# A change to a kernel

A Trainium2 kernel in raw Bass. Each change is traced through the code before it is run; then its result is given, and at the end why.

## The inputs

From the reference program:

~~~python
D_MODEL = 2048
BATCH = 1
SEQ = 256
DEPTH = 1
DEC_BATCH = 8
DEC_SEQ = 4
PAST_LEN = 1024
PAGE_SIZE = 128
MIX_WIDTH = D_MODEL
A_WIDTH = MIX_WIDTH // 2
A_GROUPS = 8
A_CH = A_WIDTH // A_GROUPS
A_CHUNK = 128
B_WIDTH = MIX_WIDTH - A_WIDTH
B_HEADS = 8
B_HEAD_DIM = B_WIDTH // B_HEADS
B_KV_HEADS = 2
B_GQA = B_HEADS // B_KV_HEADS
IDX_HEADS = 16
IDX_DIM = 64
TOPK_MAX = 256
Q_BLOCK = 128
REL_BUCKETS = 32
REL_MAX_DIST = 128
MEM_LEN = 256
MEM_HEADS = 4
MEM_HEAD_DIM = 128
MEM_WIDTH = MEM_HEADS * MEM_HEAD_DIM
N_GROUPS = 4
EXPERTS_PER_GROUP = 4
N_EXPERTS = N_GROUPS * EXPERTS_PER_GROUP
TOP_K_IN_GROUP = 2
EXPERT_FF = 512
EPS = 1e-6
IN_SIZES = (A_WIDTH, A_WIDTH, B_HEADS * B_HEAD_DIM, B_KV_HEADS * B_HEAD_DIM, B_KV_HEADS * B_HEAD_DIM, IDX_HEADS * IDX_DIM, IDX_DIM, IDX_HEADS)
IN_COLS = 2 * A_WIDTH + B_HEADS * B_HEAD_DIM + 2 * B_KV_HEADS * B_HEAD_DIM + IDX_HEADS * IDX_DIM + IDX_DIM + IDX_HEADS
kernel_name = 'hymba_gmlp_dsa_hmoe_decode_step'
~~~

The reference program's inputs, by name, type and shape:

~~~text
x_prompt: float32 [1, 256, 2048]
x_sample: float32 [8, 4, 2048]
cache_k: float32 [1, 80, 128, 2, 128]
cache_v: float32 [1, 80, 128, 2, 128]
cache_idx_k: float32 [1, 80, 128, 64]
cache_mem_k: float32 [1, 8, 256, 4, 128]
cache_mem_v: float32 [1, 8, 256, 4, 128]
page_table: int32 [8, 8]
mem_prompt: float32 [1, 256, 2048]
norm_mix: float32 [1, 2048]
w_in: float32 [1, 2048, 4688]
a_vnorm: float32 [1, 8, 128]
a_ws: float32 [1, 8, 128, 128]
a_b: float32 [1, 8, 128]
b_qnorm: float32 [1, 128]
b_knorm: float32 [1, 128]
rel_bias: float32 [32, 8]
w_out: float32 [1, 2048, 2048]
norm_mem: float32 [1, 2048]
mem_wq: float32 [1, 2048, 512]
mem_wk: float32 [1, 2048, 512]
mem_wv: float32 [1, 2048, 512]
mem_qnorm: float32 [1, 128]
mem_knorm: float32 [1, 128]
mem_wo: float32 [1, 512, 2048]
norm_ffn: float32 [1, 2048]
w_group: float32 [1, 2048, 4]
b_group: float32 [1, 4]
w_router: float32 [1, 2048, 16]
b_router: float32 [1, 16]
w_gate: float32 [1, 16, 2048, 512]
w_up: float32 [1, 16, 2048, 512]
w_down: float32 [1, 16, 512, 2048]
~~~

## The kernel

This version passes the check below. Parts that the changes do not touch are left out, as marked.

~~~python
import numpy as np
import concourse.bass as bass
from concourse import mybir
from contextlib import ExitStack
F32 = mybir.dt.float32
I32 = mybir.dt.int32
U32 = mybir.dt.uint32
ALU = mybir.AluOpType
ACT = mybir.ActivationFunctionType
AX = mybir.AxisListType
D = 2048
T = 256
NB, NS = 8, 4
R = NB * NS
NT = T + R
# ... lines 16 to 19 left out
NKEY = PAST + NS
# ... lines 21 to 37 left out
ROWS = (128, 128, R)
# ... lines 39 to 41 left out
for _name, _w in (("ident", 128), ("tril", 128), ("rank", 128), ("ones", 128), ("causal", 128),
# ... lines 43 to 54 left out
def shape_constants():
# ... lines 56 to 60 left out
    put("ident", (p == f).astype(np.float32))
# ... lines 62 to 93 left out
def decode_step(nc, consts, buckets, x_prompt, x_sample, cache_k, cache_v, cache_idx_k, cache_mem_k,
# ... lines 95 to 99 left out
    with ctx:
# ... lines 101 to 108 left out
        MSLOT = 4096
# ... lines 110 to 118 left out
        stageM = early(4096)
        vn_ = early(2048)
        vn = vn_.rearrange("p (t c) -> p t c", t=2)
        vnS = early(256).rearrange("p (c d) -> p c d", c=2)
        qT_ = early(2048)
        qT = qT_.rearrange("p (h t) -> p h t", h=8)
        qiT_ = early(2048)
        qiT = qiT_.rearrange("p (h t) -> p h t", h=8)
# ... lines 127 to 133 left out
        X = sb("X", 6144)
        hx = X[:, :].rearrange("p (t d) -> p t d", t=3)
        Kt = X[:, 0:2048]
# ... lines 137 to 142 left out
        stageK = nT_[:, 0:4096]
# ... lines 144 to 148 left out
        XN = XNN[:, 0:4400]
# ... lines 150 to 155 left out
        PB = XN[:, 0:2 * NKEY].rearrange("p (b k) -> p b k", b=2)
# ... lines 157 to 164 left out
        nine = sb("nine", MSLOT)
        mv = nine[:, 0:1024]
# ... lines 167 to 185 left out
        ident = cc("ident")
        PS = ctx.enter_context(nc.psum_tensor("PS", [128, 8, 512], F32))
# ... lines 188 to 191 left out
        def S(name):
            if name not in sems:
                sems[name] = ctx.enter_context(nc.semaphore(name))
            return sems[name]
# ... lines 196 to 203 left out
        ITEM_OF = {(k, c): n for n, (k, c, _) in enumerate(ITEMS)}
        NITEM = len(ITEMS)
        N_OUT, N_MQ = ITEM_OF["out", 0], ITEM_OF["mq", 0]
        GROUPS = {("in", 7): 3, ("in", 8): 3, ("in", 6): 2, ("in", 4): 3, ("in", 5): 3,
                  ("in", 0): 3, ("in", 1): 3, ("mk", 0): 2}
        AFTER = {n: ([("item", n - 1)] if ITEMS[n - 1][:2] in GROUPS else []) for n in range(1, N_OUT)}
# ... lines 210 to 214 left out
        AFTER[N_OUT - 1] += [("item", N_OUT - 1)]
# ... lines 216 to 230 left out
        AFTER[N_OUT - 1] = [("probs", 15), ("first_keys", 0), ("item", N_OUT - 2), ("first_keys", 1), ("value", 15), ("item", N_OUT - 1)]
# ... lines 232 to 234 left out
        STEP_GROUPS = dict(index_weights=1, spatial_weights=3, spatial=5, memory_rows=8, bias_tables=3,
                           pair=2, new=1, keys=1, raw=2, weigh=0, fold=1, score=0, probs=1, value=1, stores=0, first_keys=0)
        def strip_bank(n):
            return 2 if 8 <= n < N_OUT else 3 * (n % 2) + 2
        def groups_through(step):
            count = 0
            for n in range(N_OUT):
                steps = [("fold", n - 1)] * (n - 1 in FOLDED)
                steps += [what for kt in range(KT) for what in INSIDE.get((n, kt), [])]
                for what in AFTER[n]:
                    steps += [("fold", N_OUT - 1), what] if what == ("item", N_OUT - 1) else [what]
                for what in steps:
                    if what[0] == "item":
                        count += GROUPS[ITEMS[what[1]][:2]]
                    else:
                        count += STEP_GROUPS[what if isinstance(what, str) else what[0]]
                    if what == step:
                        return count
            return count + 1
        UNITS = [(t, h, 128 * (t + 1)) for t in range(2) for h in range(8)]
        W80 = XN[:, 0:80 * KT].rearrange("p (k n) -> p k n", k=KT)
        RELU = XN[:, 0:1024].rearrange("p (b k) -> p b k", b=2)
        RELS = XN[:, 2048:2048 + 2 * PAST].rearrange("p (j k) -> p j k", j=2)
        RELN = small[:, 320:336]
        wiS = small[0:R, 0:64]
        wiM = small[:, 64:96]
        xss, xrs = small[:, 160:163], small[:, 163:166]
        gain_rows, rs_diag, ones_row = SQ[0:64, 0:128], SQ[:, 128:128 + NT], SQ[:, 416:544]
        h_rs, h_rs2, h_x, h_t = (small[:, 352 + 34 * i:386 + 34 * i] for i in range(4))
        q_rs, q_x, q_t = vS[:, 0:136], natS[:, 120:256], SQ[:, 864:1000]
        q_sq = SQ[:, 0:3 * NT].rearrange("p (b t) -> p b t", b=3)
        gsum, gx, gt, grs = (small[:, 96 + 16 * i:112 + 16 * i] for i in range(4))
        st_max, st_neg, st_sum, st_inv = (small[:, 168 + 4 * i:172 + 4 * i] for i in range(4))
        rx, rt = small[:, 190:193], small[:, 193:196]
        PN = sb("PN", 64)
        relR, relX = relS[:, 0:8], relS[:, 8:40]
        abS = abP[:, 8:10]
        memX = stageM.rearrange("p (t d) -> p t d", t=2)
        idxP = stageM.rearrange("p (b r x) -> p b r x", b=8, r=4)
        kiTc = Kt.rearrange("p (b k) -> p b k", b=4)
# ... lines 275 to 286 stand in the diff
        QZv = QZ[:, :].rearrange("p (b c x) -> p b c x", b=8, c=2)
        MQZv = MQZ[:, :].rearrange("p (b h x) -> p b h x", b=8, h=4)
        PSF = PS[:, :, :].rearrange("p b n -> p (b n)")
        mvv = mv[:, :].rearrange("p (t c) -> p t c", t=2)
        mkTv = mkT[:, :].rearrange("p (h k) -> p h k", h=4)
        mqTv = mqT.rearrange("p (h t) -> p h t", h=4)
        SQv = SQ[:, :].rearrange("p (u k) -> p u k", u=4)
        UB = XN[:, 0:1024].rearrange("p (u k) -> p u k", u=4)
        PTU = XN[:, 3584:4096].rearrange("p (u c k) -> p u c k", u=2, c=2)
        PTU_m = X[:, 5632:6144].rearrange("p (u c k) -> p u c k", u=2, c=2)
        def mem_raw(b):
            return stageM[:, 1024 * b:1024 * b + 1024] if b < 4 else ring[:, 5 * MSLOT + 1024 * (b - 4):5 * MSLOT + 1024 * (b - 3)]
        def mem_keys(b):
            x = XN[:, 1024 * b:1024 * b + 1024] if b < 4 else C_[:, 1024 * (b - 4):1024 * (b - 3)] if b < 6 else \
                XNN[:, 5424:6448] if b == 6 else X[:, 4608:5632]
            return x.rearrange("p (h k) -> p h k", h=4)
        def mem_values(b):
            return mem_raw(b).rearrange("p (r c) -> p r c", r=2)
        PBm = XN[:, 0:256]
        PTm = XN[:, 256:512].rearrange("p (r k) -> p r k", r=2)
        m_rows = XN[:, 1024:2048]
        KEYCUT = ((0, 512), (512, 1024), (1024, NKEY))
        AXX = AX.X
        WHERE = (3, 4, 5, 2, 0, 1)
        ring_at = [ring[:, MSLOT * i:MSLOT * (i + 1)] for i in WHERE] + [XNN[:, 2352:2352 + MSLOT], NC[:, D:D + MSLOT]]
        ring_at.insert(4, nine[:, :])
        NRING = len(ring_at)
# ... lines 314 to 407 left out
        def _(sp):
            for t in range(2):
                sp.dma_start(hx[:, t, :], x_prompt[0, t * 128:(t + 1) * 128, :]).then_inc(S(f"x_in{t}"), 16)
            sp.dma_start(hx[0:R, 2, :], x_sample.rearrange("b s d -> (b s) d")).then_inc(S("x_in2"), 16)
# ... lines 412 to 451 left out
            sp.wait_ge(S("route_ready"), 1)
            nov = sp.value_load(ids_nov, min_val=0, max_val=NOVF)
            sp.wait_ge(S("moe_free"), FREED)
            with sp.Fori(0, NOVF) as b:
                with sp.If(b < nov):
                    e = sp.value_load(ids[0:1, bass.ds(b + 91, 1)], min_val=0, max_val=NEXP - 1)
                    for i, (wv, part) in enumerate(LOTS):
                        sp.wait_ge(S("moe_free"), b * NL + (FREED - NL + i + 1))
                        sp.dma_start(ring_at[SPARE[i]], lot_of(wv, e, part)).then_inc(S(f"moe_in{SPARE[i]}"), 16)
            for n, (t, x) in enumerate(LAST):
                sp.wait_ge(S("y_ready"), n + 1)
                y, row = (y_prompt, t * 128) if t < 2 else (y_sample, 0)
                sp.dma_start(bass.AP(y.tensor, row * D + 512 * x, [[D, ROWS[t]], [1024, 2], [1, 512]]),
                             hx[0:ROWS[t], t, :].rearrange("p (h x c) -> p h x c", h=2, x=2)[:, :, x, :])\
                    .then_inc(S("y_stored"), 16)
            sp.wait_ge(S("y_stored"), 16 * len(LAST))
        @block.gpsimd
        def _(pool):
            pool.wait_ge(S("gidx_ready"), 1)
            pool.wait_ge(S("misc_ready"), groups_through("memory_rows"))
            ik = cache_idx_k[0].rearrange("n (i r) d -> (n i) (r d)", r=8)
            ck = cache_k[0].rearrange("n (i r) c d -> (n i) (r c d)", r=8)
            cv = cache_v[0].rearrange("n (i r) c d -> (n i) (r c d)", r=8)
            def gather(out, table, b, done):
                nc.gpsimd.indirect_dma_start(out, None, table, bass.IndirectOffsetOnAxis(ap=gidx[:, b:b + 1], axis=0))\
                    .then_inc(S(done), 16)
            for b in range(8):
# ... lines 479 to 498 stand in the diff
            half = KT // 2 * NT
            pool.dma_start(hT1_[:, half:], xts[:, half:]).then_inc(S("xT_in"), 16)
            pool.wait_ge(S("s_o"), 8)
            pool.dma_start(hT1_[:, 0:half], xts[:, 0:half]).then_inc(S("xT_in"), 16)
            for b in range(8):
                pool.dma_start(mem_raw(b), cache_mem_k[0, b].rearrange("(p r) h d -> p (r h d)", p=128))\
                    .then_inc(S(f"mk_in{b // 2}"), 16)
            for b in range(8):
                pool.wait_ge(S("mk_turned"), 2 * b + 2)
                pool.dma_start(mem_raw(b), cache_mem_v[0, b].rearrange("(p r) h d -> p (r h d)", p=128))\
                    .then_inc(S("mv_in"), 16)
            for t in range(3):
                pool.wait_ge(S("row_out"), 4 * t + 4)
                pool.dma_start(nsc[t * 128:t * 128 + ROWS[t], :], hx[0:ROWS[t], t, :]).then_inc(S("n_out"), 16)
            pool.wait_ge(S("n_out"), 48)
            pool.wait_ge(S("tab_ready"), 1)
            pool.wait_ge(S("r_ready"), 1)
            def block_rows(b, buf, done):
                nc.gpsimd.indirect_dma_start(xg[:, buf, :], None, nsc.rearrange("t (h d) -> (t h) d", h=2),
                                             bass.IndirectOffsetOnAxis(ap=tabS[:, b:b + 1], axis=0),
                                             bounds_check=2 * NT - 1, oob_is_err=False).then_inc(S(done), 16)
            for b in range(NBK):
                if b == 1:
                    pool.wait_ge(S("xg_in0"), 16)
                if b >= 2:
                    pool.wait_ge(S("xt_ready"), b - 1)
                block_rows(b, b % 2, f"xg_in{b % 2}")
# ... lines 526 to 532 left out
        def _(pe):
            mm, tr = nc.tensor.matmul, nc.tensor.transpose
# ... lines 535 to 537 left out
            def first_rows():
                for t in range(3):
                    pe.wait_ge(S(f"x_in{t}"), 16)
                    for q in range(4):
# ... lines 542 to 546 left out
                        for i in range(4):
                            k = 4 * q + i
                            last = tr(PS[:, g % 8, 128 * i:128 * i + ROWS[t]], hx[0:ROWS[t], t, 128 * k:128 * k + 128],
                                      ident[0:ROWS[t], 0:ROWS[t]])
                        last.then_inc(S("xr_ready"), 1)
                    if t == 0:
                        pe.wait_ge(S("gain_in"), 64)
                        tr(PS[:, 7, 0:64], gain_rows, ident[0:64, 0:64]).then_inc(S("gain_t"), 1)
# ... lines 555 to 567 left out
            def products(n):
# ... lines 569 to 571 left out
                if 2 <= n < N_OUT:
# ... lines 573 to 575 left out
                for q in range(4):
# ... lines 577 to 595 left out
                    if q == 0 and 8 < n < N_OUT:
# ... lines 597 to 601 left out
                    if q == 0 and n < N_OUT and n - 1 in FOLDED:
# ... lines 603 to 605 left out
            def fold(n):
# ... lines 607 to 609 left out
                if n == 0:
                    for t in range(3):
                        last = tr(bank[0:ROWS[t], width * t:width * t + width], spart[0:width, t * 128:t * 128 + ROWS[t]],
                                  ident[0:width, 0:width])
# ... lines 614 to 626 left out
            def item_transposes(n):
# ... lines 628 to 632 left out
                if key == ("in", 6):
                    bank = group()
                    for h in range(2):
                        for t in range(2):
                            last = tr(bank[:, h * 256 + t * 128:h * 256 + t * 128 + 128],
                                      nat[:, b, t, h * 128:h * 128 + 128], ident)
                    done(last)
                else:
                    for t in range(2):
                        bank = group()
                        for j in range(4):
                            last = tr(bank[:, j * 128:j * 128 + 128], nat[:, b, t, j * 128:j * 128 + 128], ident)
                        done(last)
                if key[0] != "mk":
                    bank = group()
                    done(tr(bank[:, 0:128], natS[:, b * 128:b * 128 + 128], ident))
            def index_weights():
                item_out(pe, 0)
                bank = group()
                for half in range(2):
                    last = mm(bank[64 * half:64 * half + 64, 0:R], wiS, ident[0:R, 0:R], start=True, stop=True)
# ... lines 654 to 674 left out
            def index_keys(b):
                pe.wait_ge(S("idx_in"), 16 * 8)
                bank = group()
                for i in range(4):
                    last = tr(bank[:, i * 128:i * 128 + 128], idxP[:, b, i, :], ident)
# ... lines 680 to 689 left out
            def index_weigh(j):
# ... lines 691 to 694 left out
                for i, (a, z) in enumerate(KEYCUT):
                    rhs = RELS[:, j % 2, a:z] if i < 2 else RELN[:, NS * j:NS * j + NS]
                    last = mm(PS[32 * i:32 * i + R, i, 0:z - a], Wz[:, j * 32:j * 32 + 32], rhs, start=j == 0, stop=j == 3)
                last.then_inc(S("idx_sum"), 1)
            inside = dict(pair=index_pair, new=index_new, keys=index_keys, raw=index_raw, weigh=index_weigh, item=item_transposes)
            def own_score(u):
                t, h, nk = UNITS[u]
                if u == 0:
                    pe.wait_ge(S("misc_free"), groups_through(("item", 5)))
                if u >= 2:
                    pe.wait_ge(S("own_added"), u - 1)
                mm(PS[:, 5, 256 * (u % 2):256 * (u % 2) + nk], qT[:, h, t * 128:t * 128 + 128], kT[:, h // 4, 0:nk],
                   start=True, stop=True).then_inc(S("unit_s"), 1)
            def own_probs(u):
                nk = UNITS[u][2]
                pe.wait_ge(S("unit_normed"), u + 1)
                bank = group()
                for c in range(nk // 128):
                    last = tr(bank[:, c * 128:c * 128 + 128], UB[:, u % 4, c * 128:c * 128 + 128], ident)
                done(last)
            def own_value(u):
                t, h, nk = UNITS[u]
                pe.wait_ge(S("misc_free"), groups_through(("probs", u)))
                bank = group()
                for c in range(nk // 128):
                    last = mm(bank[:, 0:128], vP[:, c, h // 4 * 128:h // 4 * 128 + 128], PTU[:, u % 2, c, :],
                              start=c == 0, stop=c == nk // 128 - 1)
# ... lines 722 to 732 stand in the diff
                        last.then_inc(S("kt_ready"), 1)
            inside.update(score=own_score, probs=own_probs, value=own_value, stores=lambda n: None, first_keys=first_keys)
            def spatial_weights():
                pe.wait_ge(S("ws_masked"), 1)
                pe.wait_ge(S("sblk_ready"), 1)
                for half in range(2):
                    bank = group()
                    for i in range(4):
                        last = tr(bank[:, i * 128:i * 128 + 128], wsN[:, 4 * half + i, :], ident)
                    done(last)
                bank = group()
                for c in range(2):
                    last = tr(bank[:, c * 128:c * 128 + 128], SBLKn[:, c * 128:c * 128 + 128], ident)
                done(last)
            def spatial(_):
                item_normed(pe, ITEM_OF["in", 3])
                pe.wait_ge(S("misc_free"), misc[0])
                for pair in range(4):
                    bank = group()
                    for i in range(2):
                        g = 2 * pair + i
                        last = mm(bank[:, i * 256:i * 256 + 256], wsT[:, g, :], vn[:, :, g * 128:g * 128 + 128],
                                  start=True, stop=True)
                    done(last)
                bank = group()
                for c in range(2):
                    last = mm(bank[:, c * 128:c * 128 + 128], SBLK[:, c * 128:c * 128 + 128], vnS[:, c, :],
                              start=True, stop=True)
                done(last)
            def memory_rows():
                for t in range(2):
                    pe.wait_ge(S(f"mem_in{t}"), 16)
                    for q in range(4):
                        bank = group()
                        for i in range(4):
                            last = tr(bank[:, 128 * i:128 * i + 128], memX[:, t, 4 * q + i:D:KT], ident)
                        done(last)
            def bias_tables():
                pe.wait_ge(S("bkt_in"), 16)
                pe.wait_ge(S("rel_ready"), 1)
                bank = group()
                mm(bank[0:8, 0:384], relR[0:32, :], bkt[0:32, NKEY:NKEY + 384], start=True, stop=True)
                done(mm(bank[0:R, 384:388], relX, bkt[:, 1024:NKEY], start=True, stop=True))
                for i in range(2):
                    done(mm(group()[0:R, :], relX, bkt[:, 512 * i:512 * i + 512], start=True, stop=True))
            inside["spatial"] = spatial
            pe.wait_ge(S("ident_in"), 16)
            first_rows()
            steps = dict(index_weights=index_weights, spatial_weights=spatial_weights, memory_rows=memory_rows, bias_tables=bias_tables)
# ... lines 782 to 791 stand in the diff
                        inside[what[0]](what[1])
            pe.wait_ge(S("misc_free"), misc[0])
            pe.wait_ge(S("acc_out"), N_OUT)
            groups = [0]
            def kgroup():
# ... lines 797 to 823 stand in the diff
                            last = mm(PS[32 * (b % 4):32 * (b % 4) + 32, 3 * x + i, 0:z - a], QZv[:, b, c, :], keys,
                                      start=c == 0, stop=False)
                last.then_inc(S("s_qk"), 1)
                if x == 0:
                    pe.wait_ge(S("topkS"), 1)
                for i, (a, z) in enumerate(KEYCUT):
                    for d in four:
                        last = mm(PS[32 * (d % 4):32 * (d % 4) + 32, 3 * x + i, 0:z - a], cc("pick", 64)[:, 32 * d:32 * d + 32],
# ... lines 832 to 848 stand in the diff
                        rows = 32 * b
                        probs, v = (PTs[:, x, r * 128 + rows:r * 128 + rows + 32], values(4 * x + b)[:, 256 * r:256 * r + 256]) \
                            if r < 8 else (PTs[0:R, x, 1024 + rows:1024 + rows + 32], vS[0:R, :])
                        last = mm(PS[rows:rows + 32, x, 0:256], probs, v, start=r == 0, stop=r == 8)
                last.then_inc(S("s_o"), 4)
            for x in range(2):
                pe.wait_ge(S("s_o_sb"), x + 1)
                bank = kgroup()
# ... lines 857 to 863 stand in the diff
                for k in range(4):
                    kt = 4 * q + k
                    last = mm(PS[:, j, 0:NT], slot(m)[:, k, 128 * j:128 * j + 128], src[:, kt, :],
                              start=kt == 0, stop=kt == width * 4 - 1)
                return last
            def next_slot():
                m = ring_n[0]
                pe.wait_ge(S(f"ring_in{m % NSLOT}"), 16 * (m // NSLOT))
            for c in range(4):
                for q in range(4):
                    next_slot()
                    for j in range(4):
                        if c and q == 0:
                            pe.wait_ge(S("h_add"), 4 * (c - 1) + j + 1)
                        last = turned(N_OUT + c, q, j, None, mixT)
                        if q == 3 and j < 3:
                            last.then_inc(S("h_sum"), 1)
                    last.then_inc(S("ring_free"), 1)
                    ring_n[0] += 1
            def mem_key_transposes(b, r):
                if b % 2 == 0 and r == 0:
                    pe.wait_ge(S(f"mk_in{b // 2}"), 32)
                g = 2 * b + r
                if g >= 2:
                    pe.wait_ge(S("mk_laid"), g - 1)
                for h in range(4):
                    last = tr(PS[:, 6 + g % 2, h * 128:h * 128 + 128],
                              mem_raw(b)[:, 512 * r + h * 128:512 * r + h * 128 + 128], ident)
                last.then_inc(S("mk_turned"), 1)
            def query_sums(h):
# ... lines 894 to 897 left out
                mm(PS[:, 4, 8 + R * h:8 + R * h + R], cc("ones"), q_sq[:, h % 3, T:NT], start=True, stop=True)\
                    .then_inc(S("q_sums"), 1)
            pe.wait_ge(S("h_add"), 16)
            for q in range(4):
                next_slot()
                pe.wait_ge(S("h_laid"), 4 * q + 4)
                for h in range(4):
# ... lines 905 to 912 left out
                    if (q, h) == (1, 2):
# ... lines 914 to 918 left out
                        mm(PS[:, 5, 2:2 + R], cc("ones"), sq_sum[:, T:NT], start=True, stop=False)
                        mm(PS[:, 5, 2:2 + R], cc("ones"), sq_tmp[:, T:NT], start=False, stop=True).then_inc(S("h_sums"), 1)
# ... lines 921 to 939 left out
            def mem_sample_probs():
                pe.wait_ge(S("m_probs"), 1)
                for r in range(2):
                    last = tr(PS[:, 7, r * 128:r * 128 + 128], PBm[:, r * 128:r * 128 + 128], ident)
# ... lines 944 to 953 left out
            def mem_sample_turn():
                for z in range(2):
                    pe.wait_ge(S("m_o_laid"), z + 1)
                    for h in range(4):
                        last = tr(PS[:, 7 - z, 128 * h:128 * h + 128], m_rows[:, 512 * z + 128 * h:512 * z + 128 * h + 128], ident)
                    last.then_inc(S("m_turned"), 1)
            for u in range(len(UNITS_M) + 4):
# ... lines 961 to 976 left out
                if 0 <= v < len(UNITS_M):
# ... lines 978 to 980 left out
                    for c in range(2):
                        last = tr(PS[:, 2 + v % 2, c * 128:c * 128 + 128], SQv[:, v % 4, c * 128:c * 128 + 128], ident)
# ... lines 983 to 1031 left out
            def turn_rows(t):
                for q in range(4):
# ... lines 1034 to 1036 left out
                    for i in range(4):
                        last = tr(PS[0:ROWS[t], q, 128 * i:128 * i + 128], hT2[:, 4 * q + i, t * 128:t * 128 + ROWS[t]], ident)
# ... lines 1039 to 1055 left out
            def keep_clock(n):
                for i in range(n):
                    mm(PS[:, 6, :], ident, cst[:, 128:640], start=True, stop=True)
# ... lines 1059 to 1063 left out
            def rows_t(k):
                for i in range(8):
                    put = tr if i else mm
                    last = put(PS[:, i // 4, (i % 4) * 128:(i % 4) * 128 + 128], xg[:, k, i:D // 2:8], ident)
# ... lines 1068 to 1080 left out
            def combine_step(k, s):
                if s == 0:
                    if k < NFULL - 1:
                        pe.wait_ge(S("y_out_psum"), k + 1)
                    elif k == BSTAR:
# ... lines 1086 to 1160 left out
            def hidden_t(bank=3):
                for f in range(4):
                    put = tr if f else mm
# ... lines 1164 to 1280 left out
        def _(act):
# ... lines 1282 to 1284 left out
            act.dma_start(ident, consts[:, 0:128]).then_inc(S("ident_in"), 16)
# ... lines 1286 to 1307 left out
            def evacuate(n):
# ... lines 1309 to 1328 left out
                elif kind == "mv":
# ... lines 1330 to 1334 left out
            def folded(n):
# ... lines 1336 to 1338 left out
                if c == 9:
# ... lines 1340 to 1342 left out
                    A(natS[0:R, b * 128:b * 128 + 64], bank[0:R, 160:224], ACT.Copy)
                    last = A(wiS.rearrange("p (h c q) -> p h c q", h=2, c=8),
                             bc(bank[0:R, 224:240].rearrange("p (c h) -> p h c", h=2), 3, [R, 2, 8, 4]),
                             ACT.Copy, scale=1.0 / 32)
                else:
                    if (kind, c) == ("in", 6):
                        for h in range(2):
                            A(vS[0:R, h * 128:h * 128 + 128], bank[64 + 32 * h:96 + 32 * h, 0:128], ACT.Copy)
                    last = A(natS[:, b * 128:b * 128 + 128], bank[:, 0:128], ACT.Gelu if kind == "in" and c < 4 else ACT.Copy)
                gave(last)
            def item_layout(n):
# ... lines 1354 to 1375 left out
                elif c in (4, 5):
# ... lines 1377 to 1380 left out
            def index_weights():
                gave(A(wiM, take()[:, 0:R], ACT.Copy))
# ... lines 1383 to 1416 left out
            inside.update(score=own_score, probs=own_probs, value=own_value, stores=lambda n: store_item(n), first_keys=lambda b: None)
# ... lines 1418 to 1436 left out
            def store_item(n):
# ... lines 1438 to 1442 left out
                pairs = {("in", 9): lambda: [(o_ki[0, 0].rearrange("(t p) d -> p t d", p=128), nat[:, b, :, 0:64]),
                                             (o_kis[0].rearrange("b s d -> (b s) d"), natS[0:R, b * 128:b * 128 + 64])],
                         ("in", 6): lambda: [(o_k[0, 0].rearrange("(t p) h d -> p t (h d)", p=128), nat[:, b, :, 0:256]),
                                             (o_v[0, 0].rearrange("(t p) h d -> p t (h d)", p=128), vP),
                                             (o_vs[0].rearrange("b s h d -> (b s) (h d)"), vS[0:R, :])] +
# ... lines 1448 to 1470 left out
            def bias_tables():
                bank = take()
                own(A(TOEP[0:8, :], bank[0:8, 0:384], ACT.Copy))
                A(biasSm[0:R, 1024:NKEY], bank[0:R, 384:388], ACT.Copy).then_inc(S("misc_free"), 1)
                for i in range(2):
                    gave(A(biasSm[0:R, 0:PAST].rearrange("p (r x) -> p x r", r=8)[:, 64 * i:64 * i + 64, :],
                           take()[0:R, :].rearrange("p (x r) -> p x r", r=8), ACT.Copy))
                act.dma_start(toep[:, :, 0:384], bc(TOEP[0:8, :], 1, [8, 128, 384])).then_inc(S("toep_out"), 16)
            act.dma_start(qcol, mem_qnorm[0].rearrange("(d o) -> d o", o=1)).then_inc(S("gh_in"), 16)
            for i, g in ((0, b_qnorm), (1, b_knorm), (3, mem_knorm)):
                act.dma_start(gh[:, 128 * i:128 * i + 128], bass.AP(g.tensor, 0, [[0, 128], [1, 128]])).then_inc(S("gh_in"), 16)
            act.dma_start(gav[:, :], bass.AP(a_vnorm.tensor, 0, [[0, 128], [1, 1024]])).then_inc(S("gh_in"), 16)
            for j in range(4):
                act.dma_start(gavS[32 * j:32 * j + 32, :].rearrange("p (c d) -> p c d", c=2),
                              bass.AP(a_vnorm.tensor, 128 * j, [[0, 32], [512, 2], [1, 128]])).then_inc(S("gh_in"), 16)
            for c in range(2):
                for j in range(4):
                    act.dma_start(abS[32 * j:32 * j + 32, c:c + 1],
                                  bass.AP(a_b.tensor, 512 * c + 128 * j, [[0, 8], [1, 4], [1, 1]])).then_inc(S("ws_in"), 16)
                    act.dma_start(wsS[32 * j:32 * j + 32, 4 * c:4 * c + 4],
                                  bass.AP(a_ws.tensor, (4 * c + j) * 128 * 128, [[0, 8], [128, 4], [1, 4]])).then_inc(S("ws_in"), 16)
            act.dma_start(abP[:, 0:8], a_b[0].rearrange("g t -> t g"), allow_slow_non_contiguous=True).then_inc(S("ws_in"), 16)
            steps = dict(index_weights=index_weights, spatial_weights=spatial_weights, memory_rows=memory_rows, bias_tables=bias_tables)
            inside["spatial"] = spatial
            for n in range(N_OUT):
                if n - 1 in FOLDED:
                    folded(n - 1)
                for kt in range(KT):
                    for what, i in INSIDE.get((n, kt), []):
                        inside[what](i)
                evacuate(n)
# ... lines 1502 to 1507 stand in the diff
                        inside[what[0]](what[1])
                if n == 7:
                    store_item(7)
                if n == 10:
                    store_item(8)
                if n == 6:
                    act.wait_ge(S("toep_out"), 16)
                    act.dma_start(biasT, bass.AP(toep.tensor, 127, [[384, 128], [128 * 385, 8], [1, 256]])).then_inc(S("biasT_in"), 16)
                if n == 0:
                    act.dma_start(bkt, buckets).then_inc(S("bkt_in"), 16)
# ... lines 1518 to 1529 stand in the diff
                    A(PB[:, 0, :], PSF[:, 0:NKEY], ACT.Exp, bias=st_neg[:, 0:1], accum_out=st_sum[:, 0:1])\
                        .then_inc(S("s_exp"), 1)
            g = 32
            for x in range(2):
                if x:
                    act.wait_ge(S("s_max"), 2)
                    A(PB[:, 1, :], PSF[:, 1536:1536 + NKEY], ACT.Exp, bias=st_neg[:, 1:2], accum_out=st_sum[:, 1:2])\
                        .then_inc(S("s_exp"), 1)
                for part in range(3):
                    act.wait_ge(S("kt_ready"), g + 1)
                    if part < 2:
                        A(PTs[:, x, part * 512:part * 512 + 512], PS[:, 6 + g % 2, :], ACT.Copy).then_inc(S("kt_free"), 1)
                    else:
                        A(PTs[0:R, x, 1024:1152], PS[0:R, 6 + g % 2, 0:128], ACT.Copy).then_inc(S("kt_free"), 1)
                    g += 1
            for x in range(2):
                act.wait_ge(S("s_o"), 4 * (x + 1))
                A(SQ[:, 256 * x:256 * x + 256], PS[:, x, 0:256], ACT.Copy).then_inc(S("s_o_sb"), 1)
            for x in range(2):
                act.wait_ge(S("kt_ready"), g + 1)
                for c in range(2):
                    last = A(mixT[:, 8 + 4 * c:12 + 4 * c, T + 16 * x:T + 16 * x + 16].rearrange("p h (b q) -> p h b q", b=4),
                             PS[:, 6 + g % 2, 128 * c:128 * c + 128].rearrange("p (b h q) -> p h b q", b=4, h=8)[:, 4 * c:4 * c + 4],
                             ACT.Copy)
                last.then_inc(S("kt_free"), 1)
                g += 1
# ... lines 1556 to 1640 left out
            for p in range(NEXP):
# ... lines 1642 to 1645 left out
                elif p == PSTAR:
# ... lines 1647 to 1675 left out
        def _(dve):
# ... lines 1677 to 1689 left out
            def first_rows():
# ... lines 1691 to 1698 left out
                own(STT(nT_[0:R, D:2 * D], hx[0:R, 2, :], 1.0, hx[0:R, 2, :], ALU.mult, ALU.mult, accum_out=xss[0:R, 2:3]))
# ... lines 1700 to 1704 left out
                for t in range(3):
                    last = TS(rs_diag[0:ROWS[t], t * 128:t * 128 + ROWS[t]], ident[0:ROWS[t], 0:ROWS[t]], xrs[0:ROWS[t], t:t + 1],
# ... lines 1707 to 1722 left out
            def groups(ap):
# ... lines 1724 to 1726 left out
            def norm_item(n):
# ... lines 1728 to 1736 left out
                elif kind == "mk":
                    x = nat[:, b, :, :].rearrange("p t (g d) -> p (t g) d", d=128)
                    group_norm(x, 0, 8, bc(gh[:, 384:512], 1, [128, 8, 128])).then_inc(S("normed"), 1)
                elif c == 6:
# ... lines 1741 to 1745 left out
                elif c in (2, 3):
# ... lines 1747 to 1804 left out
            bestS = top8[0:R, 8:16]
# ... lines 1806 to 1813 left out
            for i in range(2):
                own(V.tensor_copy(workS[0:R, 512 * i:512 * i + 512], PS[32 * i:32 * i + R, i, :]))
            TT(workS[0:R, PAST:NKEY], PS[64:64 + R, 2, 0:NS], cc("newcausal", R), ALU.add).then_inc(S("scoreS"), 1)
            dve.wait_ge(S("scoreS"), 1)
            rounds = TOPK_S // 8
            def some_rounds(k):
                nonlocal rounds
                k = min(k, rounds)
                top_rounds(workS[0:R, :], bestS, k)
# ... lines 1823 to 1837 left out
                own(TT(buf, buf, workP[:, t, 0:nk], ALU.add))
                V.tensor_reduce(st_neg[:, u % 4:u % 4 + 1], buf, AXX, ALU.max, negate=True).then_inc(S("unit_max"), 1)
                dve.wait_ge(S("unit_exp"), u + 1)
                own(V.reciprocal(st_inv[:, u % 4:u % 4 + 1], st_sum[:, u % 4:u % 4 + 1]))
                TS(buf, buf, st_inv[:, u % 4:u % 4 + 1], None, ALU.mult).then_inc(S("unit_normed"), 1)
            def first_keys():
                for g in range(8):
                    b, c, half = g // 4, g // 2 % 2, g % 2
                    dve.wait_ge(S("kt_ready"), g + 1)
                    V.tensor_copy(keys_t(b)[:, c, 512 * half:512 * half + 512], PS[:, g % 2, :]).then_inc(S("kt_laid"), 1)
            between = {7: (8,), 11: (9,), 15: (10, 11)}
            for u in range(16):
                own_unit(u)
                for n in between.get(u, ()):
                    if n == N_OUT - 1:
                        first_keys()
                    norm_item(n)
                if u not in between:
                    some_rounds(1)
            some_rounds(rounds)
            own(TS(maskS[:, 0:PAST].rearrange("p (r x) -> p x r", r=8),
                   workS[0:R, 0:PAST].rearrange("p (x r) -> p x r", r=8), TAKEN, -BIG, ALU.not_equal, ALU.mult))
            own(TS(maskS[:, PAST:NKEY], workS[0:R, PAST:NKEY], TAKEN, -BIG, ALU.not_equal, ALU.mult))
            TT(maskS[:, PAST:NKEY], maskS[:, PAST:NKEY], cc("newcausal", R), ALU.add).then_inc(S("topkS"), 1)
            item_normed(dve, N_OUT - 1)
            V.memset(routeW, 0.0).then_inc(S("routew_zero"), 1)
            def lay_keys(b):
# ... lines 1865 to 1872 stand in the diff
                V.tensor_reduce(st_neg[:, x:x + 1], PSF[:, 1536 * x:1536 * x + NKEY], AXX, ALU.max, negate=True).then_inc(S("s_max"), 1)
            def sample_probs(x):
                dve.wait_ge(S("s_exp"), x + 1)
                own(V.reciprocal(st_inv[:, x:x + 1], st_sum[:, x:x + 1]))
# ... lines 1877 to 1884 stand in the diff
            sample_probs(0)
            lay_keys(6)
            lay_keys(7)
            sample_max(1)
            sample_probs(1)
            def add_squares(h, k, stage):
                if k == 0:
                    own(TT(sq_sum, h, h, ALU.mult))
                elif k < KT - 2:
                    own(TT(sq_tmp, h, h, ALU.mult))
                    own(TT(sq_sum, sq_sum, sq_tmp, ALU.add))
                elif k == KT - 2:
                    own(TT(sq_tmp, h, h, ALU.mult))
                    TT(sq_sum, sq_sum, sq_tmp, ALU.add).then_inc(S("h_squares"), 1)
                else:
                    dve.wait_ge(S("h_squares"), 2 * stage + 1)
                    TT(sq_tmp, h, h, ALU.mult).then_inc(S("h_squares"), 1)
            dve.wait_ge(S("xT_in"), 32)
            for k in range(KT):
                if k % 4 < 3:
                    dve.wait_ge(S("h_sum"), k // 4 * 3 + k % 4 + 1)
                else:
                    dve.wait_ge(S("ring_free"), 4 * (N_OUT + k // 4 + 1))
                TT(hT1[:, k, :], hT1[:, k, :], PS[:, k % 4, 0:NT], ALU.add).then_inc(S("h_add"), 1)
                dve.wait_ge(S("h_add"), k + 1)
                add_squares(hT1[:, k, :], k, 0)
            own(V.memset(MQZ, 0.0))
# ... lines 1912 to 1917 left out
            def by_row(out, x, rs):
                own(TT(out[:, 0:8].rearrange("p (t h) -> p t h", t=2), x[:, 0:8].rearrange("p (t h) -> p t h", t=2),
                       bc(rs[:, 0:2], 2, [128, 2, 4]), ALU.mult))
                own(TT(out[:, 8:136].rearrange("p (h r) -> p h r", h=4), x[:, 8:136].rearrange("p (h r) -> p h r", h=4),
                       bc(rs[:, 2:34], 1, [128, 4, R]), ALU.mult))
# ... lines 1923 to 1996 left out
            chosen(AS[0:R, 2:3, :], slice(2, 3), R, 1.0, ALU.is_le).then_inc(S("picked"), 1)
# ... lines 1998 to 2068 left out
            def add_rows(s, banks=6):
# ... lines 2070 to 2073 left out
                for x in range(2):
                    out = hx[0:R, 2, :].rearrange("p (h x c) -> p h x c", h=2, x=2)[:, :, x, :]
# ... lines 2076 to 2118 left out
            for p in range(NEXP):
# ... lines 2120 to 2130 left out
                elif p == PSTAR:
# ... lines 2132 to 2152 left out
            with dve.Fori(0, NOVF) as b:
                with dve.If(b < nov):
# ... lines 2155 to 2163 left out
                    for s in range(NCOMB_OV):
# ... lines 2165 to 2167 left out
                        else:
                            out = hx[0:R, 2, :].rearrange("p (h x c) -> p h x c", h=2, x=2)[:, :, s - 4, :]
# ... lines 2170 to 2201 left out
~~~

## The check

Each version is built for the chip and then run in the instruction-level simulator with its race detector on. The run must end, and the outputs must be finite and agree with the reference within bounds. A version can fail by a data race, a semaphore race, a deadlock, NaN or inf, wrong values, a read of memory that it has not written, or a refusal by the build. The simulator fills memory that was never written with NaN and refuses most reads of bytes that still belong to an earlier tile.

## Change 1, to the kernel above

~~~diff
--- before.py
+++ after.py
@@ -275,12 +275,13 @@
         wsN = Kt[:, 0:1024].rearrange("p (g s) -> p g s", g=8)
         wsT = Kt[:, 1024:2048].rearrange("p (g s) -> p g s", g=8)
         gidx = ids[:, 0:8]
+        KV_PLACES = (stageM[:, 0:2048], stageM[:, 2048:4096], nine[:, 1024:3072], stageK[:, 0:2048], stageK[:, 2048:4096])
         def staged(b):
-            return (stageM, stageK)[b % 4 // 2][:, 2048 * (b % 2):2048 * (b % 2) + 2048]
+            return KV_PLACES[b % 5]
         def keys_raw(b):
             return staged(b).rearrange("p (r c d) -> p r c d", r=8, c=2)
         def values(b):
-            return staged(b) if b < 4 else (vn_, qT_, qiT_, Kt)[b - 4]
+            return staged(8 + b) if b < 4 else (vn_, staged(12), qT_, qiT_)[b - 4]
         def keys_t(b):
             return (Kt, X[:, 2048:4096], qT_, qiT_)[b % 4].rearrange("p (c k) -> p c k", c=2)
         maskS = biasSm[R:2 * R, :]
@@ -479,20 +480,22 @@
                 gather(stageM[:, 512 * b:512 * b + 512], ik, b, "idx_in")
             pool.wait_ge(S("misc_ready"), groups_through(("raw", 3)))
             pool.dma_start(wsN, a_ws[0].rearrange("g t s -> t g s")).then_inc(S("wsn_in"), 16)
-            for b in range(12):
-                if b == 2:
+            for j in range(13):
+                if j == 3:
                     pool.wait_ge(S("ring_free"), 4 * N_OUT)
-                if b == 6:
+                if j >= 5:
+                    pool.wait_ge(S("kt_ready"), 4 * (j - 4))
+                if j < 8:
+                    gather(staged(j), ck, j, f"k_in{j % 4}" if j < 7 else "idx_in")
+                elif j < 12:
+                    gather(values(j - 8), cv, j - 8, "v_in0")
+                else:
+                    gather(values(5), cv, 5, "v_in1")
+                if j == 7:
                     pool.wait_ge(S("misc_free"), groups_through(("item", N_OUT - 1)))
                     gather(values(4), cv, 4, "v_in1")
-                if b >= 4:
-                    pool.wait_ge(S("kt_ready"), 4 * (b - 3))
-                if b < 8:
-                    gather(staged(b), ck, b, f"k_in{b % 4}")
-                else:
-                    gather(values(b - 8), cv, b - 8, "v_in0")
             pool.wait_ge(S("s_qk"), 2)
-            for b in (5, 6, 7):
+            for b in (6, 7):
                 gather(values(b), cv, b, "v_in1")
             pool.wait_ge(S("s_logits"), 2)
             pool.wait_ge(S("v_in1"), 64)
@@ -722,11 +725,12 @@
                 done(last)
             def first_keys(b):
                 pe.wait_ge(S("acc_out"), N_OUT - 1)
-                pe.wait_ge(S(f"k_in{b}"), 16)
                 for c in range(2):
                     for half in range(2):
                         g = 4 * b + 2 * c + half
-                        if g >= 2:
+                        if g >= 10:
+                            pe.wait_ge(S("kt_free"), g - 9)
+                        elif g >= 2:
                             pe.wait_ge(S("kt_laid"), g - 1)
                         for i in range(4):
                             last = tr(PS[:, g % 2, i * 128:i * 128 + 128], keys_raw(b)[:, 4 * half + i, c, :], ident)
@@ -782,10 +786,14 @@
             for n in range(N_OUT):
                 if n == 1:
                     pe.wait_ge(S("cst_in"), 16)
+                if n == N_OUT - 1:
+                    for b in range(3):
+                        pe.wait_ge(S(f"k_in{b}"), 16)
                 products(n)
                 for what in AFTER[n]:
                     if what == ("item", N_OUT - 1):
                         fold(N_OUT - 1)
+                        first_keys(2)
                     if isinstance(what, str):
                         steps[what]()
                     else:
@@ -797,27 +805,44 @@
                 g = groups[0]
                 groups[0] += 1
                 if g >= 2:
-                    pe.wait_ge(S("kt_free"), 12 + g - 1)
+                    pe.wait_ge(S("kt_free"), 14 + g - 1)
                 return PS[:, 6 + g % 2, :]
             def key_bank(g):
                 if g >= 4:
-                    pe.wait_ge(S(("kt_free", "kt_laid")[g % 2]), (0, 8)[g % 2] + (g - 4) // 2 + 1)
+                    pe.wait_ge(S(("kt_free", "kt_laid")[g % 2]), (4, 8)[g % 2] + (g - 4) // 2 + 1)
                 return PS[:, 4 + g % 4, :]
+            def turn_probs(x):
+                pe.wait_ge(S("s_probs"), x + 1)
+                for g in range(3):
+                    bank = kgroup()
+                    if g < 2:
+                        for i in range(4):
+                            r = 4 * g + i
+                            last = tr(bank[:, i * 128:i * 128 + 128], PB[:, x, 128 * r:128 * r + 128], ident)
+                    else:
+                        last = tr(bank[0:R, 0:128], PN[:, x * 32:x * 32 + 32], ident)
+                    last.then_inc(S("kt_ready"), 1)
             for x in range(2):
                 four = range(4 * x, 4 * x + 4)
-                for b in four[2 if x == 0 else 0:]:
-                    pe.wait_ge(S(f"k_in{b % 4}"), 16 * (x + 1))
+                for b in four[3 if x == 0 else 0:]:
+                    if b < 7:
+                        pe.wait_ge(S(f"k_in{b % 4}"), 16 * (x + 1))
+                    else:
+                        pe.wait_ge(S("idx_in"), 16 * 9)
                     for c in range(2):
                         for half in range(2):
-                            bank = key_bank(4 * (b - 2) + 2 * c + half)
+                            bank = key_bank(4 * (b - 3) + 2 * c + half)
                             for i in range(4):
                                 last = tr(bank[:, i * 128:i * 128 + 128], keys_raw(b)[:, 4 * half + i, c, :], ident)
                             last.then_inc(S("kt_ready"), 1)
-                pe.wait_ge(S("kt_free"), 8 * x + 4)
+                pe.wait_ge(S("kt_free"), 8 * x + 6)
                 pe.wait_ge(S("kt_laid"), 8)
+                if x:
+                    pe.wait_ge(S("kt_laid"), 18)
+                    turn_probs(0)
                 for i, (a, z) in enumerate(KEYCUT):
                     if i == 1:
-                        pe.wait_ge(S("kt_laid"), 8 * x + 12)
+                        pe.wait_ge(S("kt_laid"), 8 * x + 10)
                     for c in range(2):
                         for b in four:
                             keys = keys_t(b)[:, c, a:z] if i < 2 else kTs[:, c * 32 + 4 * b:c * 32 + 4 * b + 4]
@@ -832,17 +857,9 @@
                                   biasSm[0:64, a:z], start=False, stop=True)
                 last.then_inc(S("s_logits"), 1)
             for x in range(2):
-                pe.wait_ge(S("s_probs"), x + 1)
-                for g in range(3):
-                    bank = kgroup()
-                    if g < 2:
-                        for i in range(4):
-                            r = 4 * g + i
-                            last = tr(bank[:, i * 128:i * 128 + 128], PB[:, x, 128 * r:128 * r + 128], ident)
-                    else:
-                        last = tr(bank[0:R, 0:128], PN[:, x * 32:x * 32 + 32], ident)
-                    last.then_inc(S("kt_ready"), 1)
-                pe.wait_ge(S("kt_free"), 12 + groups[0])
+                if x:
+                    turn_probs(1)
+                pe.wait_ge(S("kt_free"), 14 + groups[0])
                 pe.wait_ge(S(f"v_in{x}"), 16 * 4)
                 for r in range(9):
                     for b in range(4):
@@ -857,7 +874,7 @@
                 for c in range(2):
                     last = tr(bank[:, 128 * c:128 * c + 128], SQ[:, 256 * x + 128 * c:256 * x + 128 * c + 128], ident)
                 last.then_inc(S("kt_ready"), 1)
-            pe.wait_ge(S("kt_free"), 12 + groups[0])
+            pe.wait_ge(S("kt_free"), 14 + groups[0])
             pe.nop().then_inc(S("moe_free"), 2)
             def turned(n, q, j, lhs, src, width=4):
                 m = ring_n[0]
@@ -1502,6 +1519,9 @@
                 for what in AFTER[n]:
                     if what == ("item", N_OUT - 1):
                         folded(N_OUT - 1)
+                        for g in range(8, 12):
+                            act.wait_ge(S("kt_ready"), g + 1)
+                            A(keys_t(2)[:, g // 2 % 2, 512 * (g % 2):512 * (g % 2) + 512], PS[:, g % 2, :], ACT.Copy).then_inc(S("kt_free"), 1)
                     if isinstance(what, str):
                         steps[what]()
                     else:
@@ -1518,12 +1538,12 @@
                 if n == 1:
                     store_item(0)
             act.preload_act_table(ACT.Exp)
-            for b in range(2, 8):
+            for b in range(3, 8):
                 if b == 4:
                     act.wait_ge(S("s_qk"), 1)
                 for c in range(2):
-                    g = 4 * (b - 2) + 2 * c
-                    act.wait_ge(S("kt_ready"), 8 + g + 1)
+                    g = 4 * (b - 3) + 2 * c
+                    act.wait_ge(S("kt_ready"), 12 + g + 1)
                     A(keys_t(b)[:, c, 0:512], PS[:, 4 + g % 4, :], ACT.Copy).then_inc(S("kt_free"), 1)
                 if b == 4:
                     act.wait_ge(S("s_max"), 1)
@@ -1865,8 +1885,8 @@
                 if b == 4:
                     dve.wait_ge(S("s_qk"), 1)
                 for c in range(2):
-                    g = 4 * (b - 2) + 2 * c + 1
-                    dve.wait_ge(S("kt_ready"), 8 + g + 1)
+                    g = 4 * (b - 3) + 2 * c + 1
+                    dve.wait_ge(S("kt_ready"), 12 + g + 1)
                     V.tensor_copy(keys_t(b)[:, c, 512:1024], PS[:, 4 + g % 4, :]).then_inc(S("kt_laid"), 1)
             def sample_max(x):
                 dve.wait_ge(S("s_logits"), x + 1)
@@ -1877,8 +1897,7 @@
                 own(TS(PB[:, x, :], PB[:, x, :], st_inv[:, x:x + 1], None, ALU.mult))
                 TT(PN[:, x * 32:x * 32 + 32].rearrange("p (b s) -> p b s", b=8), bc(PB[:, x, PAST:NKEY], 1, [128, 8, 4]),
                    cc("newmask")[:, x * 32:x * 32 + 32].rearrange("p (b s) -> p b s", b=8), ALU.mult).then_inc(S("s_probs"), 1)
-            for b in range(2, 4):
-                lay_keys(b)
+            lay_keys(3)
             sample_max(0)
             lay_keys(4)
             lay_keys(5)
~~~

### Trace

1. Hunks, in order.
- KV_PLACES: five 2048-column places: stageM low and high, `nine[:, 1024:3072]`, stageK low and high. `staged(b)` is modulo 5; values(0..3) are staged(8..11), values(4) is vn_, 5 is staged(12), 6 is qT_, 7 is qiT_.
- Pool: 13 gathers j, waits on ring_free at j==3 and kt_ready from j==5, key 7 signalling idx_in, value 5 moved before `s_qk`.
- PE first_keys: the k_in wait removed; kt_free for g>=10; banks 0 and 1.
- PE item loop: three k_in waits before products(N_OUT-1); first_keys(2) after the last fold.
- PE sample part: kgroup base 14, key_bank base 4, new turn_probs, key numbering b-3, turn_probs(0) moved ahead of the x=1 logits.
- PE value loop and later wait: base 14.
- ACT: four copies into keys_t(2) (qT_), kt_free; loop starts at 3.
- DVE: lay_keys(2) dropped, numbering b-3.

2. Places by trip. Keys j=0..7 go to places 0,1,2,3,4,0,1,2; j=8..11 to 3,4,0,1; j=12 to 2. Is each earlier key turned before overwriting? `kt_ready, 4 * (j - 4)`: j=5 waits 4, so key 0 (groups 0 to 3) is done; j=7 waits 12, key 2; j=8 waits 16, key 3; j=10 waits 24, key 5; j=12 waits 32, key 7. PE alone increments kt_ready, with key groups in order 0..31 before turn_probs(0). Each count matches the previous tenant of its place.

3. Who else owns the places? stageK lies in nT_, read by the products; j=3 is its first use, behind `ring_free, 4 * N_OUT`. stageM was idxP; the raw(3) wait stands ahead as before. Place 2 is new: gathered at j=2 with only the raw(3) wait. `mv` is columns 0:1024, disjoint. `nine[:, :]` is also an expert ring slot, but mv must outlive the sample attention, so loads into it belong to a later phase. What else lives in columns 1024:3072, if anything, would be in lines left out; no printed line shows a further overlap.

4. k_in semaphores. k_in0 gets j=0 and j=4. Could PE's wait for 16 be met by j=4? j=4 is issued after `ring_free, 4 * N_OUT`, which needs products(N_OUT-1), and PE waits 16 on k_in0, 1, 2 before those products. So 16 can only be j=0. j=5 and j=6 come later still. k_in3 gets only j=3, since j=7 uses idx_in. In x=1, keys 4, 5, 6 wait 32 on k_in0, 1, 2. Key 7 waits idx_in 144: eight earlier gathers give 128, consumed by index_keys; j=7 comes after kt_ready 12. The Trainium skill says two DMAs in flight sharing a semaphore can satisfy a partial count early; here each partial wait has a single possible set. v_in0 is waited only at 64, from j=8..11; v_in1 only at 64, from values 4, 5, 6, 7.

5. Deadlock at the early wait? j=0..2 need raw(3), an inside step, and no ring_free of the last item. PE at n=N_OUT-1 therefore waits on issuable gathers, provided raw(3) is placed earlier; INSIDE is left out, though the passing code already gathered the first two keys for a first_keys that runs among the last item's steps.

6. first_keys(2): g=8..11. g=8 waits kt_laid 7, which frees bank 0 from g=6. g=9 waits kt_laid 8, g=7 in bank 1. g=10 waits kt_free 1, ACT's copy of g=8; g=11 waits 2. ACT waits kt_ready 9..12 after folded(N_OUT-1); PE issues fold(N_OUT-1) first. DVE's `first_keys()` runs before norm_item(N_OUT-1) and needs only groups 0..7. No cycle: DVE finishes 8, PE issues 8 and 9, ACT copies, PE continues into the item. Different banks are touched by ACT and PE at one time, as the skill's collision rule requires.

7. Is qT_ dead when ACT writes key 2? Its printed reader is own_score; unit 15's score precedes probs(15), value(15) and first_keys(2) on PE. The skill states that MATMULs complete in program order, so kt_ready 9 covers them. qT_ next feeds QK at x=0.

8. Sample x=0: only b=3, key_bank g=0..3, banks 4..7, behind the misc_free and acc_out waits. ACT does even groups (kt_free 4 to 6), DVE odd (kt_laid 8 to 10). `kt_free, 8*x+6` gives 6; `kt_laid` 8, then 10 at i==1. Banks 0 and 1 are thereby clear of first_keys before logits write banks 0..2. Key 2's ACT copies are within the 6.

9. x=1: b=4..7, g=4..19. g=4 waits kt_free 5, ACT's copy of g=0; g=5 waits kt_laid 9, DVE's g=1; g=18 waits 12, g=19 waits 16, which are g=14 and g=15. ACT and DVE waits `12 + g + 1` match PE's group number 12+g. Final totals: kt_free 4+2*5=14, kt_laid 8+2*5=18.

10. turn_probs(0) now uses banks 6 and 7 between the key transposes and the x=1 logits. Are they clear? `kt_free` 14 and `kt_laid` 18 precede it. It needs s_probs 1: DVE runs sample_probs(0) after lay_keys(5), ahead of 6 and 7, and ACT's first exp sits at b==4. kgroup g=2 waits 15, given by ACT's copy of g=0, which stands before ACT's `s_max, 2`. So ACT frees the bank without needing the x=1 logits. Those logits use banks 3..5, whose keys are drained.

11. PTs[:, 0] is now written before the x=1 QK has read keys and QZ. Does it alias them? Its placement is left out; PB and PTs together take 2056+2304=4360 columns, which fits XN's 4400, but that is not printed. keys_t lies in X, qT_, qiT_, outside XN.

12. Value loop: x=0 waits 14+3=17, x=1 14+6=20; ACT's g=32 start agrees with 12+20=32 key groups. kgroup continues 6 and 7 with 14+g-1. Logit banks 0 and 1 are finished with before the value matmuls, since s_probs 1 follows max and exp.

13. values(6), values(7) overwrite keys_t(6), keys_t(7) after s_qk 2. values(4) into vn_ keeps its item wait. The later mem_raw loads into stageM follow s_o 8. Kt no longer holds values, which only loosens the hT1_ load. All operands are ordinary ACT, PE and DVE forms.

14. Forecast: every count closes. The riskiest new access is the j=2 gather into `nine[:, 1024:3072]`: its reuse is closed by `kt_ready` 12 and 32, while its first write rests on unseen neighbours in `nine`. A pass is expected, with a data race there the leading alternative.

Verdict before the run: it passes the check (chance of passing: 76 in 100).

### Result

The version passed the check. It also gave the right result on a Trainium2 chip.

## Why change 1 passed

A near version failed with a semaphore race:

~~~text
SemaphoreRace: PE (I-2309) waits for semaphore $140 k_in3 >= 16, which can be met by Pool (I-839) (incremented it to 16) and also by Pool (I-854) (incremented it to 32): on hardware the wait may pass after either.
~~~

From that version to this one:

~~~diff
--- before.py
+++ after.py
@@ -487,5 +487,5 @@
                     pool.wait_ge(S("kt_ready"), 4 * (j - 4))
                 if j < 8:
-                    gather(staged(j), ck, j, f"k_in{j % 4}")
+                    gather(staged(j), ck, j, f"k_in{j % 4}" if j < 7 else "idx_in")
                 elif j < 12:
                     gather(values(j - 8), cv, j - 8, "v_in0")
@@ -826,5 +826,8 @@
                 four = range(4 * x, 4 * x + 4)
                 for b in four[3 if x == 0 else 0:]:
-                    pe.wait_ge(S(f"k_in{b % 4}"), 16 * (x + 1))
+                    if b < 7:
+                        pe.wait_ge(S(f"k_in{b % 4}"), 16 * (x + 1))
+                    else:
+                        pe.wait_ge(S("idx_in"), 16 * 9)
                     for c in range(2):
                         for half in range(2):
~~~

The easiest place to break is semaphore reuse between gathers. With five places, the Pool gather at j=7 waits only `kt_ready, 4 * (j - 4)` = 12: key 2 has been turned, but PE may still be waiting for key 3. In the near version j=7 signalled k_in3, as j=3 did. PE's `k_in3 >= 16` could then be met by either gather, which is the message: Pool I-839 to 16 (likely j=3) and I-854 to 32 (likely j=7). That this wait could be met by either of two increments comes from the message. The DMA skill page gives the hardware reason: DMAs in flight on one semaphore can fill its count before the first has landed.

This version sends j=7 to `idx_in` and PE waits `16 * 9`. Its eight earlier gathers give 128, and kt_ready 12 comes from PE after its index_keys waits, so 144 needs j=7.

The kernel before change 1 also put two gathers on k_in3, but the second waited kt_ready 16, that is, until key 3 was turned. For k_in0, k_in1 and k_in2 the three waits placed before `products(n)` at N_OUT-1 do that work: the second gathers sit behind `ring_free, 4 * N_OUT`.

The trace in hindsight. Step 4 decided it: k_in3 gets only j=3, and the earlier k_in waits precede the second gathers. It closed exactly the near version's fault, though step 14 ranked the j=2 gather into `nine` as riskier. The recounts hold: kt_free 14, kt_laid 18, 32 key groups, 4360 columns.

Steps resting on left-out lines: 3 (the other tenants of `nine` and what reads nT_), 5 (the placement of raw(3) in INSIDE), 11 (where PTs lies) and 13 (that Kt only "loosens the hT1_ load"). The pass shows no fault from these in the checked run; the correct chip result is one run and proves no ordering.

To carry over. When a change loosens the wait before a gather that reuses a completion semaphore, check that the consumer has passed its earlier wait on that semaphore, or that the gathers which that wait counts have completed, before the later gather can be issued; a free buffer place does not show that.
